# A change to a kernel

A Trainium2 kernel in Tile. Each change is traced through the code before it is run; then its result is given, and at the end why.

## The inputs

From the reference program:

~~~python
D_MODEL = 1024
BATCH = 1
SEQ = 1024
DEPTH = 1
DEC_BATCH = 8
DEC_SEQ = 4
PAST_LEN = 256
PAGE_SIZE = 128
R_HEADS = 8
R_HD = 64
R_WIDTH = R_HEADS * R_HD
LORA_W = 64
LORA_A = 64
SHIFT_COLS = 3 * R_WIDTH + LORA_W + LORA_A
GN_EPS = 64e-5
A_GROUPS = ((128, 1), (512, 4), (2048, 16))
N_GROUPS = 3
A_HEADS = 4
A_HD = 128
A_QKV_W = N_GROUPS * A_HEADS * A_HD
A_WIDTH = A_HEADS * A_HD
N_IN = SHIFT_COLS + R_WIDTH + 3 * A_QKV_W + A_WIDTH + 2 * D_MODEL
ALPHA = (2 * DEPTH) ** 0.25
BETA = (8 * DEPTH) ** -0.25
LN_EPS = 1e-5
NEG = -1e30
kernel_name = "rwkv7_dilated_attn_hybrid_step"
F32 = jnp.float32
_drawn_inputs = setup_inputs
def setup_inputs(seed: int = 0) -> dict:
    key = jax.random.key(seed)
    ks = jax.random.split(key, 32)
    n = lambda i, shape: jax.random.normal(ks[i], shape, F32)
    L = DEPTH
    col_scale = np.ones((N_IN,), np.float32)
    col_scale[2 * R_WIDTH:3 * R_WIDTH] = BETA
    v0 = SHIFT_COLS + R_WIDTH + 2 * A_QKV_W
    col_scale[v0:v0 + A_QKV_W] = BETA
    wb = [min(w, PAST_LEN) for (w, _) in A_GROUPS]
    return {
        "x_prompt": n(0, (BATCH, SEQ, D_MODEL)),
        "x_sample": n(1, (DEC_BATCH, DEC_SEQ, D_MODEL)),
        "cache_kv_g1": n(2, (L, DEC_BATCH, wb[0], 2, A_HEADS, A_HD)),
        "cache_kv_g2": n(3, (L, DEC_BATCH, wb[1], 2, A_HEADS, A_HD)),
        "cache_kv_g3": n(4, (L, DEC_BATCH, wb[2], 2, A_HEADS, A_HD)),
        "state_rwkv_wkv": 0.5 * n(5, (L, DEC_BATCH, R_HEADS, R_HD, R_HD)),
        "state_rwkv_shift": n(6, (L, DEC_BATCH, SHIFT_COLS)),
        "w_in": n(7, (L, D_MODEL, N_IN)) * (D_MODEL ** -0.5) * jnp.asarray(col_scale),
        "b_gate": 0.1 * n(8, (L, 2 * D_MODEL)),
        "mu_shift": jax.random.uniform(ks[9], (L, SHIFT_COLS), F32),
        "w0": jax.random.uniform(ks[10], (L, R_WIDTH), F32, -3.0, 1.0),
        "w_w2": n(11, (L, LORA_W, R_WIDTH)) * (LORA_W ** -0.5),
        "a0": 0.5 * n(12, (L, R_WIDTH)),
        "w_a2": n(13, (L, LORA_A, R_WIDTH)) * (LORA_A ** -0.5),
        "k_k": 0.85 + 0.05 * n(14, (L, R_WIDTH)),
        "k_a": 1.0 + 0.05 * n(15, (L, R_WIDTH)),
        "r_k": 0.1 * n(16, (L, R_HEADS, R_HD)),
        "lnx_g": 1.0 + 0.05 * n(17, (L, R_WIDTH)),
        "lnx_b": 0.02 * n(18, (L, R_WIDTH)),
        "w_oa": n(19, (L, R_WIDTH, D_MODEL)) * (R_WIDTH ** -0.5),
        "w_ob": n(20, (L, A_WIDTH, D_MODEL)) * (A_WIDTH ** -0.5),
        "w_out": n(21, (L, D_MODEL, D_MODEL)) * (D_MODEL ** -0.5) * BETA,
        "ln_g": 1.0 + 0.05 * n(22, (L, D_MODEL)),
        "ln_b": 0.02 * n(23, (L, D_MODEL)),
    }
def setup_inputs(seed=0):
    import zlib
    import numpy as np
    out = dict(_drawn_inputs(seed))
    spreads = {}
    factors = {'cache_kv_g1': 4.056,
     'cache_kv_g2': 6.054,
     'cache_kv_g3': 8.0,
     'b_gate': 8.0,
     'k_k': 13.905,
     'lnx_g': 7.474,
     'lnx_b': 28.673,
     'w_ob': 3.139,
     'ln_b': 2.913,
     'r_k': 3.765}
    for name, (base, spread) in spreads.items():
        noise = np.random.default_rng([zlib.crc32(name.encode()), seed]).standard_normal(out[name].shape)
        drawn = base * np.exp(spread * noise) if base else spread * noise
        out[name] = __import__('jax').numpy.asarray(drawn.astype(out[name].dtype))
    for name, factor in factors.items():
        out[name] = (out[name] * factor).astype(out[name].dtype)
    return out
~~~

## The kernel

This version passes the check below. Parts that the changes do not touch are left out, as marked.

~~~python
import itertools
import math
from contextlib import ExitStack
import numpy as np
import concourse.bass as bass
import concourse.tile as tile
from concourse import mybir
from concourse._compat import with_exitstack
F32 = mybir.dt.float32
F32R = mybir.dt.float32r
I32 = mybir.dt.int32
AF = mybir.ActivationFunctionType
ALU = mybir.AluOpType
AX = mybir.AxisListType
P = 128
D = 1024
KT = D // P
SEQ = 1024
NB = 8
NT = 4
NS = NB * NT
TOK = SEQ + NS
CH = TOK // 3
NCOL = 9344
PJ = 4
PIECE = 3
D_PN, D_KR, D_AT, D_G, D_W, D_INV, D_UP = 0.65, 1.81, 7.0, 0.2, 2.09, 0.9, 14.4
D_PM, D_HOP, D_ST, D_GN, D_IN, D_WU = 0.53, 0.99, 1.54, 12.6, 11.0, 0.48
RS = 8
CDEC = math.exp(-0.5)
ALPHA = 2.0 ** 0.25
SCALE = 1.0 / math.sqrt(128.0)
NEG = -1e30
GN_EPS = 64e-5
LN_EPS = 1e-5
Q0, K0, V0 = 2176, 3712, 5248
ZA0, GR0, GA0 = 6784, 7296, 8320
def _constants():
    r = np.arange(P)
    ident = np.eye(P, dtype=np.float32)
    bones = (r[:, None] // 64 == r[None, :] // 64).astype(np.float32)
    cm = []
# ... lines 43 to 53 left out
    xinit = (np.arange(32)[None, None, :] == 4 * c1 + q).astype(np.float32).reshape(P, 256)
    cst = np.concatenate([ident, bones, cm[0], cm[1], rmask, xinit], 1)
    cst2 = np.concatenate([prev, cur, m3], 1)
    return np.ascontiguousarray(cst, np.float32), np.ascontiguousarray(cst2, np.float32)
def _sample_mask():
    t = np.arange(P)[:, None] % NT
    pos = np.arange(256)[None, :]
    col = [pos[:, :128] >= t, pos % 4 == t, pos[:, :64] // 16 == t]
    new = np.arange(NT)[None, :]
    col += [new <= t, new == t, new == t]
    return np.ascontiguousarray(np.where(np.concatenate(col, 1), 0.0, NEG), np.float32)
CST, CST2 = _constants()
SMASK = _sample_mask()
XI0 = 1024
@with_exitstack
def tile_layer(ctx: ExitStack, tc: tile.TileContext, A: dict, O: list):
    nc = tc.nc
    V, S, G, T, SP = nc.vector, nc.scalar, nc.gpsimd, nc.tensor, nc.sync
    PSUM = bass.MemoryType.PSUM
    cpool = ctx.enter_context(tc.tile_pool(name="cpool", bufs=1))
    xpool = ctx.enter_context(tc.tile_pool(name="xpool", bufs=1))
    wpool = ctx.enter_context(tc.tile_pool(name="wpool", bufs=2))
    pspool = ctx.enter_context(tc.tile_pool(name="pspool", bufs=1, space=PSUM))
    dpool = ctx.enter_context(tc.tile_pool(name="dpool", bufs=1, space=bass.MemoryType.DRAM))
    uid = [0]
    def mk(pool, shape, tag, bufs=None, dt=F32):
        uid[0] += 1
        return pool.tile(list(shape), dt, tag=tag, name=f"{tag}_{uid[0]}", bufs=bufs)
    def ps(tag, cols=512, parts=P):
        pool = pspool if tag == "pj" else pp[0]
        return mk(pool, [parts, cols], tag, {"pj": PJ, "sc": 2, "g": 6 - PJ, "s": 1, "t": 2, "o": 1}[tag])
    ident = mk(cpool, [P, P], "ident")[:]
    def load_x(pool, i):
        n = P if i < 8 else NS
        t = mk(pool, [P, D], "m", 4)
        src = A["x_prompt"][0, i * P : (i + 1) * P, :] if i < 8 else A["x_sample"].rearrange("b t d -> (b t) d")
        SP.dma_start(t[:n, :], src)
        return t
    rw_stack = ctx.enter_context(ExitStack())
    rp = rw_stack.enter_context(tc.tile_pool(name="rp", bufs=1))
    pp = [rw_stack.enter_context(tc.tile_pool(name="pp1", bufs=1, space=PSUM))]
    cst = mk(rp, [P, XI0 - P], "cst")
    bones, rmask = cst[:, 0:128], cst[:, 384:896]
    cmask = cst[:, 128:384].rearrange("p (a b) -> p a b", a=2)
    SP.dma_start(ident, A["cst"][:, 0:P])
    xload = [load_x(rp, i) for i in range(3)]
    prow = mk(rp, [P, P], "so", 1)
# ... lines 101 to 107 left out
    def put_x(i, xt):
        n = P if i < 8 else NS
        sl = slice(i * P, i * P + n)
        for h in range(2):
            b = ps(("g", "sc")[h])
            bv = b.rearrange("p (k t) -> p k t", k=4)[:, :, :n]
            for k in range(4):
                kk = 4 * h + k
                T.transpose(bv[:, k, :], xt[:n, kk * P : (kk + 1) * P], ident[:n, :n])
            hi = xhi[h][:, :, sl]
            S.activation(hi, bv, AF.Copy)
            V.tensor_tensor(xlo[h][:, :, sl], bv, hi.bitcast(F32), ALU.subtract)
    def rsqrt(y, x, t):
        V.tensor_scalar(y.bitcast(I32), x.bitcast(I32), -0.5, float(0x5F3759DF), ALU.mult, ALU.add)
        for _ in range(3):
            V.scalar_tensor_tensor(t, y, -0.5, x, ALU.mult, ALU.mult)
            V.tensor_tensor(t, t, y, ALU.mult)
            V.scalar_tensor_tensor(y, t, 1.5, y, ALU.add, ALU.mult)
    def load_w(src, n=4):
        raw = mk(wpool, [P, n, P], "wraw", 2)
        SP.dma_start(raw[:], src)
        hi = mk(wpool, [P, n, P], "whi", 3, dt=F32R)
        lo = mk(wpool, [P, n, P], "wlo", 3, dt=F32R)
        S.activation(hi[:], raw[:], AF.Copy)
        V.tensor_tensor(lo[:], raw[:], hi.bitcast(F32)[:], ALU.subtract)
        return hi, lo
    def w_cols(c0):
        return A["w_in"][0, :, c0 : c0 + P].rearrange("(k p) c -> p k c", p=P)
    def mm3(out, w, hi, lo, first=True, last=True, part=range(12)):
        for n in part:
            wi, x = ((0, hi), (1, hi), (0, lo))[n // 4]
            T.matmul(out, w[wi][:, n % 4, :], x[:, n % 4, :], start=first and n == 0, stop=last and n == 11)
# ... lines 140 to 152 left out
    def project(c0, consume):
        for _ in project_steps(c0, consume):
            pass
    zd = mk(dpool, [8, P, TOK], "zd")
    def silu(dst):
        def consume(c, b):
            t, t2 = mk(rp, [P, CH], "zt", 2), mk(rp, [P, CH], "zt", 2)
            S.activation(t2[:], b[:], AF.Tanh, scale=0.5)
            V.scalar_tensor_tensor(t[:], t2[:], 1.0, b[:], ALU.add, ALU.mult)
            SP.dma_start(dst[:, c * CH : (c + 1) * CH], t[:])
        return consume
# ... lines 164 to 170 left out
    for c in range(3):
        sl = slice(c * CH, (c + 1) * CH)
        bank = ps("pj", CH)
# ... lines 174 to 176 left out
        if c == 2:
            prm = mk(cpool, [P, 57], "prm")
            b = ps("g")
            T.transpose(b[:, 0:57], prow[0:57, :], ident[:57, :57])
            V.tensor_copy(prm[:], b[:, 0:57])
    srow = mk(rp, [P, P], "so", 1)
# ... lines 183 to 188 left out
    b = ps("g")
    T.transpose(b[:, 0:104], srow[0:104, :], ident[:104, :104])
    V.tensor_copy(shT[:], b[:, 0:104])
    shT = shT.rearrange("p (b s) -> p b s", s=13)
# ... lines 193 to 200 left out
    llo = mk(rp, [P, 512], "llo", dt=F32R)
    S.activation(lhi[:], lraw, AF.Copy)
    V.tensor_tensor(llo[:], lraw, lhi.bitcast(F32)[:], ALU.subtract)
    sM = mk(cpool, [P, 13, NS], "sM")
    zl = mk(cpool, [P, 9, 13], "zl")
    npr = lambda c: CH if c < 2 else SEQ - 2 * CH
    def shifted(s, M):
        mu, om = prm[:, MU + s : MU + s + 1], der[:, OMM + s : OMM + s + 1]
        lst = mk(rp, [P, 2], "lst", 2)
        def consume(c, b):
            n, t0 = npr(c), c * CH
            S.activation(M[:, t0 : t0 + n], b[:, 0:n], AF.Copy, scale=om)
            V.scalar_tensor_tensor(M[:, t0 + 1 : t0 + n], b[:, 0 : n - 1], mu, M[:, t0 + 1 : t0 + n], ALU.mult, ALU.add)
            if c:
                V.scalar_tensor_tensor(M[:, t0 : t0 + 1], lst[:, c - 1 : c], mu, M[:, t0 : t0 + 1], ALU.mult, ALU.add)
            if c < 2:
                V.tensor_copy(lst[:, c : c + 1], b[:, n - 1 : n])
            else:
                bs = b[:, n:CH].rearrange("p (b t) -> p b t", t=NT)
                ms = sM[:, s, :].rearrange("p (b t) -> p b t", t=NT)
                S.activation(sM[:, s, :], b[:, n:CH], AF.Copy, scale=om)
                V.scalar_tensor_tensor(ms[:, :, 1:NT], bs[:, :, 0 : NT - 1], mu, ms[:, :, 1:NT], ALU.mult, ALU.add)
                V.scalar_tensor_tensor(ms[:, :, 0], shT[:, :, s], mu, ms[:, :, 0], ALU.mult, ALU.add)
                V.tensor_copy(zl[:, :, s], b[:, n - 1 : CH : NT])
        return consume
    gd = mk(dpool, [16, P, TOK], "gd")
    yd = mk(dpool, [8, P, TOK], "yd")
    lorh = mk(rp, [P, TOK], "lorh", dt=F32R)
    lorl = mk(rp, [P, TOK], "lorl", dt=F32R)
    lor = mk(rp, [P, D], "m", 4)
    project(1536, shifted(12, lor))
    S.activation(lor[0:64, :], lor[0:64, :], AF.Tanh)
    S.activation(sM[0:64, 12, :], sM[0:64, 12, :], AF.Tanh)
    for src, sl in ((lor[:], slice(0, SEQ)), (sM[:, 12, :], slice(SEQ, TOK))):
        S.activation(lorh[:, sl], src, AF.Copy)
        V.tensor_tensor(lorl[:, sl], src, lorh[:, sl].bitcast(F32), ALU.subtract)
    def lora(outs, sl):
        pairs = ((lhi, lorh), (llo, lorh), (lhi, lorl))
        for n, (w, x) in enumerate(pairs):
            for out, half, j in outs:
                rows = slice(64 * half, 64 * half + 64)
                cols = slice(P * j, P * j + P)
                T.matmul(out, w[rows, cols], x[rows, sl], start=n == 0, stop=n == 2)
    def gate(dst, col):
        def consume(c, b):
            t = mk(rp, [P, CH], "zt", 2)
            S.activation(t[:], b[:], AF.Tanh, scale=0.5, bias=der[:, HB + col : HB + col + 1])
            SP.dma_start(dst[:, c * CH : (c + 1) * CH], t[:])
        return consume
    def unit(j, hf, Mr, Mk, Mv, st, out):
        sl = slice(512 * hf, 512 * hf + 512)
        t_ = lambda tag="t", n=6: mk(rp, [P, 512], tag, n)
        c2p = lambda a: a.rearrange("p (a b c) -> p a b c", a=4, b=2)
        sq = t_()
        S.activation(sq[:], Mk[:, sl], AF.Square, scale=prm[:, KK + j : KK + j + 1])
        pn = ps("g")
        for c2 in range(4):
            T.matmul(pn[:, 2 * c2 : 2 * c2 + 2], sq[:, c2 * P : (c2 + 1) * P], bones[:, 0:P:64], start=True, stop=True)
        yield (0.4, 0.0)
        nt = mk(rp, [P, 24], "nt", 1)
        n2, rn, tn = nt[:, 0:8], nt[:, 8:16], nt[:, 16:24]
        V.tensor_scalar(n2, pn[:, 0:8], 1e-24, None, ALU.max)
        rsqrt(rn, n2, tn)
        rb = t_()
        V.tensor_copy(rb.rearrange("p (a b) -> p a b", a=8), rn.unsqueeze(2).to_broadcast([P, 8, 64]))
        pw, pa = ps("g"), ps("g")
        lora(((pw[:], 0, j), (pa[:], 1, j)), sl)
        yield (1.3, D_PN)
        sg = t_()
        S.activation(sg[:], pw[:], AF.Tanh, scale=0.5, bias=der[:, HW0 + j : HW0 + j + 1])
        ta = t_()
        S.activation(ta[:], pa[:], AF.Tanh, scale=0.5, bias=der[:, HA0 + j : HA0 + j + 1])
        V.tensor_scalar(sg[:], sg[:], 1.0, None, ALU.add)
        lam = t_()
        V.tensor_tensor_scan(lam[:], rmask, sg[:], 0.0, ALU.mult, ALU.add)
        while done["scan"] < 2 * j + hf - 1:
            yield None
        E = mk(rp, [P, 8, 65], "E", 2)
        G.memset(E[:, :, 0:1], 1.0)
        S.activation(E[:, :, 1:65], lam.rearrange("p (a b) -> p a b", a=8), AF.Exp, scale=-0.5 * CDEC)
        Ei = t_()
        S.activation(Ei[:], lam[:], AF.Exp, scale=0.5 * CDEC)
        Ev = E.rearrange("p (a b) c -> p a b c", b=2)
        yield (0.0, D_KR)
        pn = ps("g")
        for c2 in range(4):
            T.transpose(pn[:, c2 * P : (c2 + 1) * P], rb[:, c2 * P : (c2 + 1) * P], ident)
        kkn = t_()
        V.scalar_tensor_tensor(kkn[:], Mk[:, sl], prm[:, KK + j : KK + j + 1], pn[:], ALU.mult, ALU.mult)
        KR = mk(rp, [P, 4, 4, 64], "KR", 2)
        V.tensor_tensor(KR[:, :, 1:3, :], c2p(kkn), Ev[:, :, :, 0:64], ALU.mult)
        V.tensor_tensor(KR[:, :, 0:4:3, :], c2p(Mr[:, sl]), Ev[:, :, :, 1:65], ALU.mult)
        bt = t_()
        V.scalar_tensor_tensor(bt[:], ta[:], 1.0, kkn[:], ALU.add, ALU.mult)
        f2 = t_()
        S.activation(f2[:], ta[:], AF.Identity, scale=der[:, KAH + j : KAH + j + 1], bias=der[:, KA2 + j : KA2 + j + 1])
        k2 = t_()
        V.tensor_tensor(k2[:], Mk[:, sl], f2[:], ALU.mult)
        BK = mk(rp, [P, 4, 4, 64], "BK", 1)
        V.scalar_tensor_tensor(BK[:, :, 1:3, :], c2p(bt), 0.5, c2p(Ei), ALU.mult, ALU.mult)
        V.tensor_tensor(BK[:, :, 0:4:3, :], c2p(k2), c2p(Ei), ALU.mult)
        rk = t_()
        V.scalar_tensor_tensor(rk[:], Mr[:, sl], prm[:, RK + j : RK + j + 1], k2[:], ALU.mult, ALU.mult)
        done["prep"] += 1
        yield (0.45, D_AT)
        AT = mk(rp, [P, 2, 8, P], "AT", 2)
        for h in range(2):
            pA = [ps("g") for e in range(2)]
            for q in range(4):
                c = 4 * h + q
                for e in range(2):
                    rows = slice(64 * e, 64 * e + 64)
                    T.matmul(
                        pA[e][:, q * P : (q + 1) * P],
                        BK[rows, c // 2, 2 * (c % 2) : 2 * (c % 2) + 2, :],
                        KR[rows, c // 2, 2 * (c % 2) : 2 * (c % 2) + 2, :],
                        start=True, stop=True,
                    )
            for e in range(2):
                V.tensor_tensor(
                    AT[:, e, 4 * h : 4 * h + 4, :].rearrange("p (a b) c -> p a b c", b=2),
                    pA[e].rearrange("p (a b c) -> p a b c", a=2, b=2),
                    cmask.unsqueeze(1).to_broadcast([P, 2, 2, P]),
                    ALU.mult,
                )
            yield (1.7, D_G)
        masked.append((j, hf, AT))
        while done["norm"] < 2 * j + hf - 1:
            yield None
        bon = t_("bon", 2)
        pb = ps("g")
        T.matmul(pb[:], bones, rk[:], start=True, stop=True)
        V.tensor_tensor(bon[:], pb[:], Mv[:, sl], ALU.mult)
        yield (0.85, D_G)
        W = mk(rp, [P, 8, P], "W", 2)
        pv = ps("g")
        for c2 in range(4):
            T.transpose(pv[:, c2 * P : (c2 + 1) * P], Mv[:, 512 * hf + c2 * P : 512 * hf + (c2 + 1) * P], ident)
        for p in range(2):
            rows = slice(64 * p, 64 * p + 64)
            S.activation(W[rows, p::2, :], pv[rows, :].rearrange("p (a b) -> p a b", a=4), AF.Copy)
        yield (0.45, D_G)
        BT = mk(rp, [P, 8, P], "BT", 2)
        for h in range(2):
            pt = ps("g")
            for q in range(4):
                c = 4 * h + q
                T.transpose(pt[:, q * P : (q + 1) * P], BK[:, c // 2, 2 * (c % 2) : 2 * (c % 2) + 2, :], ident)
            S.activation(BT[:, 4 * h : 4 * h + 4, :], pt.rearrange("p (a b) -> p a b", a=4), AF.Copy)
            yield (0.45, D_W)
        R0 = mk(rp, [P, 4, P], "R0", 2)
        pr = ps("g")
        for c2 in range(4):
            for e in range(2):
                for p in range(2):
                    u, v = slice(64 * (1 - p), 64 * (1 - p) + 64), slice(64 * p, 64 * p + 64)
                    T.matmul(
                        pr[u, c2 * P + 64 * e : c2 * P + 64 * e + 64], AT[v, e, 2 * c2 + p, u], W[v, 2 * c2 + p, 64 * e : 64 * e + 64],
                        start=True, stop=True,
                    )
        S.activation(R0[:], pr.rearrange("p (a b) -> p a b", a=4), AF.Copy)
        yield (1.0, D_G)
        out.append((j, hf, KR, AT, W, BT, R0, E, bon, st))
    def inverse(j, hf, AT, out):
        Yd = mk(dpool, [2, 2, 2, 4, 32, 32], f"Yd{j}{hf}")
        Xd = mk(dpool, [2, 2, 2, 4, 32, 32], f"Xd{j}{hf}")
        blk = lambda p, b, w: AT[64 * (1 - p) + 32 * b : 64 * (1 - p) + 32 * b + 32, w, p::2, 64 * (1 - p) + 32 * b : 64 * (1 - p) + 32 * b + 32]
        for p in range(2):
            for b in range(2):
                SP.dma_start(Yd[p, b].rearrange("e c j i -> j e c i"), blk(p, b, slice(0, 2)))
        Y = mk(rp, [P, 32, 32], "Y", 1)
        for q in range(4):
            SP.dma_start(Y[32 * q : 32 * q + 32], Yd.rearrange("p b e c j i -> (p b e c) j i"))
        X = mk(rp, [P, 8, 32], "X", 1)
        SP.dma_start(X[:], A["cst"][:, XI0:].rearrange("p (a b) -> p a b", a=8))
        for r in range(31):
            m, n = r // 4 + 1, 31 - r
            tm = mk(rp, [P, 80], "tm", 2)[:, 0 : m * n].rearrange("p (a b) -> p a b", a=m)
            V.tensor_tensor(
                tm, Y[:, r : r + 1, r + 1 : 32].to_broadcast([P, m, n]), X[:, 0:m, r : r + 1].to_broadcast([P, m, n]), ALU.mult
            )
            V.tensor_tensor(X[:, 0:m, r + 1 : 32], X[:, 0:m, r + 1 : 32], tm, ALU.subtract)
            if r % 2:
                yield (0.0, D_INV)
        for q in range(4):
            SP.dma_start(
                Xd.rearrange("p b e c (a q) i -> q (p b e c) a i", q=4)[q],
                X[32 * q : 32 * q + 32],
            )
        out.append((Xd, blk))
    def scan(j, hf, KR, AT, W, BT, R0, E, bon, st, Xd, blk, out):
        T1 = mk(rp, [P, 8, 32], "T1", 1)
        quads = [(p, 64 * (1 - p), n, n // 4, 2 * (n % 4) + p) for p in range(2) for n in range(8)]
        for p in range(2):
            u = 64 * (1 - p)
            for b in (1, 0):
                SP.dma_start(blk(p, b, slice(0, 2)), Xd[p, b].rearrange("e c j i -> j e c i"))
            V.transpose(T1[u : u + 32], AT[u : u + 32, :, p::2, u : u + 32])
        both = [quads[8 * p + n] for n in range(8) for p in range(2)]
        pm = ps("sc")
        for _, u, n, e, c in both:
            T.matmul(
                pm[u + 32 : u + 64, 32 * n : 32 * n + 32], AT[u : u + 32, e, c, u + 32 : u + 64], T1[u : u + 32, n, :],
                start=True, stop=True,
            )
        for p in range(2):
            u = 64 * (1 - p)
            S.activation(T1[u + 32 : u + 64], pm[u + 32 : u + 64, 0:256].rearrange("p (a b) -> p a b", a=8), AF.Copy, scale=-1.0)
        yield (0.5, D_PM)
        pg = ps("sc")
        for _, u, n, e, c in both:
            T.matmul(
                pg[u : u + 32, 32 * n : 32 * n + 32], T1[u + 32 : u + 64, n, :], AT[u + 32 : u + 64, e, c, u + 32 : u + 64],
                start=True, stop=True,
            )
        for p in range(2):
            u = 64 * (1 - p)
            S.activation(
                AT[u : u + 32, :, p::2, u + 32 : u + 64], pg[u : u + 32, 0:256].rearrange("p (a b c) -> p a b c", a=2, b=4), AF.Copy
            )
        yield (0.6, D_PM)
        Ot = mk(rp, [P, 4, P], "Ot", 2)
        for c in range(8):
            p, c2 = c % 2, c // 2
            u, v = slice(64 * (1 - p), 64 * (1 - p) + 64), slice(64 * p, 64 * p + 64)
            S0, S1 = st[c % 2], st[1 - c % 2]
            SD = mk(rp, [P, P], "SD", 1)
            S.activation(SD[:], S0[:], AF.Copy, scale=E[:, c, 64:65])
            pr = ps("sc")
            T.matmul(pr[:, 0:P], KR[:, c2, 2 * p : 2 * p + 2, :], S0[:], start=True, stop=True)
            R = mk(rp, [P, P], "R", 1)
            V.tensor_tensor(R[u], pr[u, 0:P], R0[u, c2, :], ALU.add)
            S.activation(Ot[v, c2, :], pr[v, 0:P], AF.Copy)
            yield (0.2, D_HOP)
            pu = ps("sc")
            for e in range(2):
                T.matmul(pu[u, 64 * e : 64 * e + 64], AT[u, e, c, u], R[u, 64 * e : 64 * e + 64], start=True, stop=True)
            S.activation(W[u, c, :], pu[u, 0:P], AF.Copy, scale=-1.0)
            yield 0.4, D_WU
            pS = ps("sc")
            T.matmul(pS[:, 0:P], BT[:, c, :], W[:, c, :], start=True, stop=True)
            for e in range(2):
                d = slice(64 * e, 64 * e + 64)
                V.scalar_tensor_tensor(S1[d, d], pS[d, d], E[d, c, 64:65], SD[d, d], ALU.mult, ALU.add)
            yield (0.2, D_ST)
        po = ps("g")
        for c in range(8):
            c2, v = c // 2, slice(64 * (c % 2), 64 * (c % 2) + 64)
            for e in range(2):
                T.matmul(
                    po[v, c2 * P + 64 * e : c2 * P + 64 * e + 64], AT[:, e, c, v], W[:, c, 64 * e : 64 * e + 64],
                    start=True, stop=True,
                )
        V.tensor_tensor(Ot[:], Ot[:], po.rearrange("p (a b) -> p a b", a=4), ALU.add)
        yield (2.0, 0.0)
        out.append((j, hf, Ot, bon))
    def norm(j, hf, Ot, bon):
        sl = slice(512 * hf, 512 * hf + 512)
        t_ = lambda tag, n: mk(rp, [P, 512], tag, n)
        Og = Ot.rearrange("p a (b c) -> p (a b) c", b=2)
        m8 = mk(rp, [P, 8], "m8", 1)
        V.tensor_reduce(m8[:], Og, AX.X, ALU.add)
        V.tensor_scalar(m8[:], m8[:], 1.0 / 64.0, None, ALU.mult)
        V.tensor_tensor(Og, Og, m8.unsqueeze(2).to_broadcast([P, 8, 64]), ALU.subtract)
        sq = t_("sz", 2)
        S.activation(sq[:], Ot.rearrange("p a b -> p (a b)"), AF.Square)
        v8 = mk(rp, [P, 8], "v8", 1)
        V.tensor_reduce(v8[:], sq.rearrange("p (a b) -> p a b", a=8), AX.X, ALU.add)
        V.tensor_scalar(v8[:], v8[:], 1.0 / 64.0, GN_EPS, ALU.mult, ALU.add)
        nt = mk(rp, [P, 24], "nt", 1)
        r8 = nt[:, 0:8]
        rsqrt(r8, v8[:], nt[:, 8:16])
        V.tensor_tensor(Og, Og, r8.unsqueeze(2).to_broadcast([P, 8, 64]), ALU.mult)
        yield (0.0, D_GN)
        po = ps("g")
        for c2 in range(4):
            T.transpose(po[:, c2 * P : (c2 + 1) * P], Ot[:, c2, :], ident)
        y = Ot.rearrange("p a b -> p (a b)")
        S.activation(y, po[:], AF.Identity, scale=prm[:, LG + j : LG + j + 1], bias=prm[:, LB + j : LB + j + 1])
        V.tensor_tensor(y, y, bon[:], ALU.add)
        sz = t_("sz", 2)
        SP.dma_start(sz[:], zd[j, :, sl])
        V.tensor_tensor(y, y, sz[:], ALU.mult)
        SP.dma_start(yd[j, :, sl], y)
    def state_out(j, st):
        b = ps("g")
        T.transpose(b[:, 0:P], st[0][:], ident)
        so = mk(rp, [P, P], "so", 1)
        S.activation(so[:], b[:, 0:P], AF.Copy)
        for e in range(2):
            d = slice(64 * e, 64 * e + 64)
            S.dma_start(O[8][0, 0, 2 * j + e], so[d, d])
    fill = [(1664 + P * f, silu(zd[f])) for f in range(1, 4)]
    fill += [(GR0 + P * f, gate(gd[f], f)) for f in range(16)]
    fill += [(ZA0 + P * f, silu(zd[4 + f])) for f in range(4)]
    pbc = lambda o: prm[:, o : o + 4].unsqueeze(2).to_broadcast([P, 4, NS])
    dbc = lambda o: der[:, o : o + 4].unsqueeze(2).to_broadcast([P, 4, NS])
    bns = mk(cpool, [P, 4, NS], "bns")
    vd = mk(dpool, [8, NS, 6, 64], "vd")
    def sample_rows():
        sgs, tas, nS, tS = (mk(rp, [P, 512], "t", 6)[:, 0:P].rearrange("p (a b) -> p a b", a=4) for _ in range(4))
        rS, kS_, vS_ = (sM[:, 4 * i : 4 * i + 4, :] for i in range(3))
        bs = [ps("g") for half in range(2)]
        for j in range(4):
            lora([(bs[half][:, NS * j : NS * j + NS], half, j) for half in range(2)], slice(SEQ, TOK))
        yield 0.6, D_G
        for b, dst, off in ((bs[0], sgs, HW0), (bs[1], tas, HA0)):
            for j in range(4):
                S.activation(dst[:, j, :], b[:, NS * j : NS * j + NS], AF.Tanh, scale=0.5, bias=der[:, off + j : off + j + 1])
        vec = mk(rp, [P, SEQ], "m", 4)[:, 0 : 24 * NS].rearrange("p (a b c) -> p a b c", a=6, b=4)
        V.tensor_scalar(sgs, sgs, 1.0, None, ALU.add)
        S.activation(vec[:, 0], sgs, AF.Exp, scale=-0.5 * CDEC)
        G.tensor_tensor(vec[:, 1], kS_, pbc(KK), ALU.mult)
        G.tensor_tensor(tS, vec[:, 1], vec[:, 1], ALU.mult)
        yield 0.0, 2.0
        b = ps("g")
        T.matmul(b[:, 0:P], bones, tS.rearrange("p a b -> p (a b)"), start=True, stop=True)
        nf = lambda a: a.rearrange("p a b -> p (a b)")
        V.tensor_scalar(nf(nS), b[:, 0:P], 1e-24, None, ALU.max)
        rS2 = mk(rp, [P, 512], "t", 6)
        rsqrt(rS2[:, 0:P], nf(nS), rS2[:, P : 2 * P])
        G.tensor_tensor(vec[:, 1], vec[:, 1], rS2[:, 0:P].rearrange("p (a b) -> p a b", a=4), ALU.mult)
        V.scalar_tensor_tensor(vec[:, 2], tas, 1.0, vec[:, 1], ALU.add, ALU.mult)
        V.tensor_scalar(vec[:, 2], vec[:, 2], 0.5, None, ALU.mult)
        G.tensor_tensor(vec[:, 3], tas, dbc(KAH), ALU.mult)
        G.tensor_tensor(vec[:, 3], vec[:, 3], dbc(KA2), ALU.add)
        G.tensor_tensor(vec[:, 3], vec[:, 3], kS_, ALU.mult)
        G.tensor_copy(vec[:, 4], rS)
        G.tensor_copy(vec[:, 5], vS_)
        G.tensor_tensor(tS, rS, vec[:, 3], ALU.mult)
        G.tensor_tensor(tS, tS, pbc(RK), ALU.mult)
        yield 0.2, 4.0
        b = ps("g")
        T.matmul(b[:, 0:P], bones, tS.rearrange("p a b -> p (a b)"), start=True, stop=True)
        V.tensor_tensor(bns[:], b[:, 0:P].rearrange("p (a b) -> p a b", a=4), vS_, ALU.mult)
        vt = mk(rp, [P, SEQ], "m", 4)[:, 0 : 6 * P].rearrange("p (a b) -> p a b", a=6)
        for h in range(2):
            yield 0.3, 1.0
            b = ps("g")
            for i in range(3):
                T.transpose(b[:, i * P : (i + 1) * P], vec[:, 3 * h + i].rearrange("p a b -> p (a b)"), ident)
            S.activation(vt[:, 3 * h : 3 * h + 3, :], b[:, 0 : 3 * P].rearrange("p (a b) -> p a b", a=3), AF.Copy)
        for hh in range(8):
            src = vt[NS * (hh // 2) : NS * (hh // 2) + NS, :, 64 * (hh % 2) : 64 * (hh % 2) + 64]
            SP.dma_start(vd[hh], src)
        yield 0.3, 1.0
        b = ps("g")
        T.transpose(b[0:117, 0:P], zl.rearrange("p a b -> p (a b)"), ident)
        zo = mk(rp, [P, P], "so", 1)
        V.tensor_copy(zo[0:117, :], b[0:117, 0:P])
        SP.dma_start(O[10][0, 0].rearrange("(a b) -> a b", b=P), zo[0:13, :])
        SP.dma_start(O[11][0].rearrange("s (a b) -> (s a) b", b=P), zo[13:117, :])
    pairs, ready, masked, inv, looped = {}, [], [], [], []
    done = {"unit": 0, "prep": 0, "scan": 0, "inv": 0, "norm": 0}
    def pair_tiles():
        for j in range(4):
            M, st = {}, [mk(rp, [P, P], f"st{i}", 2) for i in range(2)]
            for t in st:
                G.memset(t[:], 0.0)
            for c0, i, o in ((512, 1, 4), (0, 0, 0), (1024, 2, 8)):
                yield (lambda: True) if i == 1 else (lambda: done["prep"] >= 2 * j)
                M[i] = mk(rp, [P, SEQ], "m", 4)
                yield from project_steps(c0 + P * j, shifted(o + j, M[i]), PIECE)
            pairs[j] = M, st
    def products():
        pt = pair_tiles()
        gate_ = next(pt)
        while gate_ or fill:
            if gate_ and gate_():
                for _ in range(6 * PIECE):
                    next(pt)
                    yield
                gate_ = next(pt, None)
            elif fill:
                for _ in project_steps(*fill.pop(0), PIECE):
                    yield
            else:
                yield None
    def units():
        for u in range(8):
            j, hf = u // 2, u % 2
            while j not in pairs:
                yield None
            M, st = pairs[j]
            yield from unit(j, hf, M[0], M[1], M[2], st, ready)
            done["unit"] += 1
        yield from sample_rows()
    def inverses():
        for u in range(8):
            while len(masked) <= u:
                yield None
            yield 0.0, D_IN
            yield from inverse(*masked[u], inv)
            yield 0.0, D_UP
            done["inv"] += 1
    def scans():
        for u in range(8):
            while done["inv"] <= u or done["unit"] <= u:
                yield None
            args = ready[u]
            yield from scan(*args, *inv[u], looped)
            if args[1]:
                state_out(args[0], args[9])
                yield 0.1, 0.0
            done["scan"] += 1
    def norms():
        for u in range(8):
            while done["scan"] <= u:
                yield None
            yield from norm(*looped[u])
            yield 0.45, 0.0
            done["norm"] += 1
    def run_streams():
        now, piece = 0.0, 72 * 0.148 / (6 * PIECE)
        streams, prods = [[0.0, scans()], [0.0, norms()], [0.0, inverses()], [0.0, units()]], products()
        while streams or prods:
            for x in streams:
                if x[0] <= now:
                    r = next(x[1], 0)
                    if r == 0:
                        streams.remove(x)
                        break
                    if r is not None:
                        now += r[0]
                        x[0] = now + r[1]
                        break
            else:
                if prods and next(prods, 0) == 0:
                    prods = None
# ... lines 630 to 633 left out
    stash = ctx.enter_context(tc.tile_pool(name="stash", bufs=1))
    qS, kS, vS = (mk(stash, [P, 4, 3, NS], n) for n in ("qS", "kS", "vS"))
    hd_stack = ctx.enter_context(ExitStack())
    sp = hd_stack.enter_context(tc.tile_pool(name="sp", bufs=1))
    ap = hd_stack.enter_context(tc.tile_pool(name="ap", bufs=1))
    pp[0] = hd_stack.enter_context(tc.tile_pool(name="pp2", bufs=1, space=PSUM))
# ... lines 640 to 643 left out
    def rec_load():
        Ss = mk(sp, [P, 32, 64], "Ss")
        kv = mk(sp, [P, NT, 5, 64], "kv")
        vv = mk(sp, [P, NT, 32], "vv")
        oo = mk(sp, [P, NT, 32], "oo")
        for vh in range(2):
            rows = slice(64 * vh, 64 * vh + 64)
            SP.dma_start(Ss[rows], A["state_rwkv_wkv"][0].rearrange("b h (w v) k -> w h b v k", w=2)[vh])
            SP.dma_start(kv[rows], vd.rearrange("h (b t) i k -> (h b) t i k", t=NT)[:, :, 0:5, :])
            SP.dma_start(vv[rows], vd.rearrange("h (b t) i (w v) -> w (h b) t i v", t=NT, w=2)[vh, :, :, 5, :])
        rec.update(S=Ss, kv=kv, vv=vv, oo=oo)
    def rec_step(t, w):
        Ss, kv, vv, oo = (rec[n] for n in ("S", "kv", "vv", "oo"))
        part = slice(8 * w, 8 * w + 8)
        R = Ss[:, part, :]
# ... lines 659 to 673 left out
    def rec_some(n):
        for x in itertools.islice(rec_ops, n):
            tc.keep_in_program_order(x)
    def rec_out():
# ... lines 678 to 697 left out
        for j in range(4):
            T.transpose(b[:, NS * j : NS * j + NS], og[:, 2 * j : 2 * j + 2, :], ident[0:NS, 0:NS])
        yS = mk(sp, [P, 4, NS], "yS")
        zS = mk(sp, [P, 4, NS], "zS")
# ... lines 702 to 707 left out
    DIL = (1, 4, 16)
    def classes(t, d):
        return t.rearrange("p (c i) -> p c i", c=d)
    def keep(tiles, tag, bufs, d, stash):
        def consume(c, b):
            n, t0 = npr(c), c * CH
            if c == 0:
                tiles[tag] = mk(ap, [P, SEQ], tag, bufs)
            dst = tiles[tag]
            S.activation(
                classes(dst[:], d)[:, :, t0 // d : (t0 + n) // d], b[:, 0:n].rearrange("p (i c) -> p c i", c=d), AF.Copy
            )
            if c == 2:
                V.tensor_copy(stash, b[:, n:CH])
        return consume
    def kv_out(g, h, which, tok, blocks):
        dst = O[2 + 2 * g][0, 0, :, which, h, :]
        if g == 0:
            SP.dma_start(dst, tok[:, 0, :])
        elif g == 1:
            SP.dma_start(dst.rearrange("(i c) e -> i c e", c=4), tok[:, blocks, :])
        else:
            for cl in range(2):
                SP.dma_start(
                    dst.rearrange("(i a c) e -> c i a e", a=8, c=2)[cl], tok[64 * cl : 64 * cl + 64, blocks, :]
                )
    def attend(h, g, qT, kT, vT, ml, os_):
# ... lines 735 to 743 left out
        def values():
            st["Vt"] = mk(ap, [P, 8, P], "Vt", 2)
            st["bt"] = mk(ap, [P, SEQ], "bt", 1)
            st["vs"] = mk(dpool, [SEQ, P], f"vs{g}{h}")
            V.transpose(st["bt"][:], vT[:])
        def values_out():
            bt, vs = st["bt"], st["vs"]
            for i in range(4):
                rows = slice(32 * i, 32 * i + 32)
                S.dma_start(
                    vs[:, rows].rearrange("(j t) x -> t j x", t=32), bt[rows, :].rearrange("t (j x) -> t j x", x=32)
                )
        def values_in():
            S.dma_start(st["Vt"][:], st["vs"].rearrange("(b p) e -> p b e", p=P))
            kv_out(g, h, 1, st["Vt"][:, 7:8, :] if g == 0 else st["Vt"], (None, slice(1, 8, 2), slice(0, 8))[g])
        def old_keys():
            st["bt"] = mk(ap, [P, SEQ], "bt", 1)
            w = len(kb) * P
            src = kT.rearrange("p (b x) -> p b x", b=8)[:, kb[0] : 8 : kb[1] - kb[0] if len(kb) > 1 else 1, :]
            V.transpose(st["bt"][:, 0:w].rearrange("p (b x) -> p b x", x=P), src)
        def old_keys_out():
            n, w = (4, 4, 2)[g], len(kb) * P
            dst = O[2 + 2 * g][0, 0, :, 0, h, :].rearrange("(j t c) e -> t c j e", t=32, j=n)
            for i in range(4):
                rows = slice(32 * i, 32 * i + 32)
                S.dma_start(dst[:, :, :, rows], st["bt"][rows, 0:w].rearrange("t (c j x) -> t c j x", j=n, x=32))
        def scores(blocks):
# ... lines 771 to 779 left out
            for i, n, r in parts:
                T.matmul(r, qT[:, i * P : (i + 1) * P], kT[:, keys[i][0] * P : keys[i][0] * P + n], start=True, stop=True)
            for i, n, r in parts:
                V.tensor_tensor_reduce(
                    out=Sm[:, i, 0:n], in0=r, in1=m3 if g == 2 else m12[:, 256 - n : 256], scale=1.0,
                    scalar=NEG, op0=ALU.add, op1=ALU.max, accum_out=ml[:, g, 0, i : i + 1],
                )
            nm = mk(ap, [P, 4], "nm", 2)
            V.tensor_scalar(nm[:, 0 : len(blocks)], ml[:, g, 0, blocks[0] : blocks[-1] + 1], -SCALE, None, ALU.mult)
            for x, i in enumerate(blocks):
                n = P * len(keys[i])
                S.activation(
                    Sm[:, i, 0:n], Sm[:, i, 0:n], AF.Exp, scale=SCALE, bias=nm[:, x : x + 1], accum_out=ml[:, g, 1, i : i + 1]
                )
        pieces = [(i, m, ks[m]) for i, ks in enumerate(keys) for m in range(len(ks))]
        def turn(x):
            part = pieces[x : x + 4]
            b = ps("t")
            for n, (i, m, _) in enumerate(part):
                T.transpose(b[:, n * P : (n + 1) * P], st["Sm"][:, i, m * P : (m + 1) * P], ident)
            PT = mk(ap, [P, 512], "PT", 2)
            w = len(part) * P
            if (x // 4) % 2:
                S.activation(PT[:, 0:w], b[:, 0:w], AF.Copy)
            else:
                V.tensor_copy(PT[:, 0:w], b[:, 0:w])
            st["PT", x] = PT
        def weigh(x):
            PT = st["PT", x]
            for n, (i, m, kb_) in enumerate(pieces[x : x + 4]):
# ... lines 810 to 818 left out
                if i % 4 == 3 and m == len(keys[i]) - 1:
                    S.activation(o[:, (i // 4) * 512 : (i // 4 + 1) * 512], po[:], AF.Copy)
        def both(f, g_):
            return lambda: (f(), g_())
        n = 4 if g == 2 else 2
        sc = [(lambda i: lambda: scores(list(range(i, i + n))))(i) for i in range(0, 8, n)]
        steps += [values, sc[0], values_out, sc[1], values_in] + sc[2:] + [old_keys]
        xs = list(range(0, len(pieces), 4))
        last = old_keys_out
# ... lines 828 to 867 left out
    def s_scores(h, g, Sa, sm):
# ... lines 869 to 872 left out
        def turn(u, q):
            if q == 0:
                st["c"] = cache_keys(g, h, u)
            kt = mk(sp, [P, 512], "KT", 2)
            V.transpose(kt[:, 0 : 4 * rows], st["c"][:, 4 * q : 4 * q + 4, :].rearrange("p b n -> p (b n)"))
            st["kt"] = kt
        def score(u, q):
            if u == 0 and q == 0:
                st["b"] = ps("s")
            kt = st["kt"]
            nb = 4 * rows // n
            for i in range(nb):
                bb = 4 * u + nb * q + i
                s_, r = bb // 4, slice(32 * (bb % 4), 32 * (bb % 4) + 32)
                T.matmul(
                    st["b"][r, s_ * n : s_ * n + n], qS[:, h, g, :], kt[:, i * n : i * n + n],
                    start=True, stop=True, tile_position=(0, r.start),
                )
        def mask():
            if g == 0:
                Sa[0] = mk(sp, [P, 2, 460], "Sa")
            V.tensor_tensor_reduce(
                out=Sa[0][:, :, off : off + n], in0=st["b"][:, 0 : 2 * n].rearrange("p (s n) -> p s n", s=2),
                in1=smask[:, off : off + n].unsqueeze(1).to_broadcast([P, 2, n]), scale=1.0,
                scalar=NEG, op0=ALU.add, op1=ALU.max, accum_out=sm[:, g : g + 1],
            )
        def new():
            b = ps("s")
            for bb in range(NB):
                s_, r = bb // 4, slice(32 * (bb % 4), 32 * (bb % 4) + 32)
                for gg in range(3):
                    T.matmul(
                        b[r, 12 * s_ + 4 * gg : 12 * s_ + 4 * gg + 4], qS[:, h, gg, :], kS[:, h, gg, 4 * bb : 4 * bb + 4],
                        start=True, stop=True, tile_position=(0, r.start),
                    )
            V.tensor_tensor_reduce(
                out=Sa[0][:, :, 448:460], in0=b[:, 0:24].rearrange("p (s n) -> p s n", s=2),
                in1=smask[:, 448:460].unsqueeze(1).to_broadcast([P, 2, 12]), scale=1.0,
                scalar=NEG, op0=ALU.add, op1=ALU.max, accum_out=sm[:, 3:4],
            )
            V.tensor_reduce(sm[:, 4:5], sm[:, 0:4], AX.X, ALU.max)
            V.tensor_scalar(sm[:, 4:5], sm[:, 4:5], -SCALE, None, ALU.mult)
            for s_ in range(2):
                S.activation(Sa[0][:, s_], Sa[0][:, s_], AF.Exp, scale=SCALE, bias=sm[:, 4:5], accum_out=sm[:, 5 + s_ : 6 + s_])
            V.reciprocal(sm[:, 5:7], sm[:, 5:7])
        steps, last = [], None
# ... lines 919 to 927 left out
    def s_values(h, Sa, sm):
        st = {}
        def turn_new():
            kvn = st["kvn"] = mk(sp, [96, 2, P], "kvn", 1)
            b = ps("t")
            for i, src in enumerate((kS, vS)):
                T.transpose(b[0:96, i * P : (i + 1) * P], src[:, h], ident)
            S.activation(kvn[:], b[0:96, 0 : 2 * P].rearrange("p (a b) -> p a b", a=2), AF.Copy)
            for g in range(3):
                SP.dma_start(O[3 + 2 * g][0].rearrange("b t w h e -> (b t) w h e")[:, :, h, :], kvn[32 * g : 32 * g + 32])
            c = st["c3"] = cache(2, 1, h, 0)
            for g in range(3):
                for t in range(NT):
                    SP.dma_start(c[64 + 4 * g + t : 65 + 4 * g + t], kvn[32 * g + t : 32 * g + 32 : NT, 1, :])
        def turn(s_):
            if s_ == 0:
                st["PT"] = [mk(sp, [P, 512], "KT", 2).rearrange("p (a b) -> p a b", a=4) for _ in range(2)]
            PT = st["PT"][s_]
            b = ps("t")
            for i in range(4):
                w = min(P, 460 - i * P)
                T.transpose(b[0:w, i * P : (i + 1) * P], Sa[0][:, s_, i * P : i * P + w], ident)
            if s_:
                V.tensor_copy(PT[:, 0:3], b[:, 0:384].rearrange("p (a b) -> p a b", a=3))
                V.tensor_copy(PT[0:76, 3], b[0:76, 384:512])
            else:
                S.activation(PT[:, 0:3], b[:, 0:384].rearrange("p (a b) -> p a b", a=3), AF.Copy)
                S.activation(PT[0:76, 3], b[0:76, 384:512], AF.Copy)
        def pv(bb, i, v, first, last):
            s_, r = bb // 4, slice(32 * (bb % 4), 32 * (bb % 4) + 32)
            n = v.shape[0]
            T.matmul(st["po"][s_][r, 0:P], st["PT"][s_][0:n, i, r], v, start=first, stop=last, tile_position=(0, r.start))
        def pv0():
            st["po"] = [ps("o"), ps("s")]
            c = cache(0, 1, h, 0)
            for bb in range(NB):
                pv(bb, 0, c[:, bb, :], True, False)
        def pv1(u):
            c = cache(1, 1, h, u)
            for a in range(2):
                for bb in range(4 * u, 4 * u + 4):
                    pv(bb, 1 + a, c[:, 2 * (bb % 4) + a, :], False, False)
        def pv2():
            c = st["c3"]
            for bb in range(NB):
                pv(bb, 3, c[0:76, bb, :], False, True)
            on = st["on"] = mk(sp, [P, 2, P], "son", 1)
            for s_ in range(2):
                V.tensor_scalar(on[:, s_], st["po"][s_][:, 0:P], sm[:, 5 + s_ : 6 + s_], None, ALU.mult)
        def out():
            b = ps("t")
            for s_ in range(2):
                T.transpose(b[:, s_ * P : (s_ + 1) * P], st["on"][:, s_], ident)
            zs = mk(sp, [P, 2, NS], "zs", 1)
            SP.dma_start(zs[:, 0], zd[4 + h, :, SEQ:TOK])
            sb = lambda a: a.rearrange("p (s b t) -> p s b t", s=2, b=4)
            own = b[:, 0:288].rearrange("p (s b x) -> p s b x", s=2, b=4)[:, :, :, 0:NT]
            V.tensor_tensor(sb(zs[:, 1]), own, sb(zs[:, 0]), ALU.mult)
            SP.dma_start(yd[4 + h, :, SEQ:TOK], zs[:, 1])
        return [turn_new, lambda: turn(0), lambda: turn(1), pv0, lambda: pv1(0), lambda: pv1(1), pv2, out]
    def stats(h, g, ml, N):
        if g == 0:
            b = ps("t")
            T.transpose(b[0:16, 0:P], ml[:, 0].rearrange("p s b -> p (s b)"), ident)
            mt = mk(ap, [16, P], "mt", 2)
            S.activation(mt[:], b[0:16, 0:P], AF.Copy)
            for s_ in range(2):
                SP.dma_start(N[:, s_, 0, :], mt[8 * s_ : 8 * s_ + 8, :].rearrange("b (w x) -> b w x", x=16))
# ... lines 996 to 1007 left out
    def combine(h, N, os_):
        M = mk(ap, [64, 16], "nM", 1)
# ... lines 1010 to 1012 left out
        V.tensor_tensor(E3[:], N[:, 0], M.unsqueeze(1).to_broadcast([64, 3, 16]), ALU.subtract)
        S.activation(E3[:], E3[:], AF.Exp, scale=SCALE)
        V.tensor_tensor(N[:, 1], N[:, 1], E3[:], ALU.mult)
        V.tensor_tensor(M[:], N[:, 1, 0, :], N[:, 1, 1, :], ALU.add)
# ... lines 1017 to 1036 left out
    def interleave(products, slots):
        done = 0
        total = len(steps)
        for n, _ in enumerate(products):
            while steps and done < (n + 1) * total // slots:
                steps.pop(0)()
                done += 1
            rec_some(1)
    def in_turn(*gens):
        for g in gens:
            yield from g
    rec_load()
    for h in range(4):
        ml = mk(ap, [P, 3, 2, 8], "ml", 2)
        N = mk(ap, [64, 2, 3, 16], "N", 2)
# ... lines 1052 to 1080 left out
    def split(raw, hi, lo):
        S.activation(hi, raw, AF.Copy)
        V.tensor_tensor(lo, raw, hi.bitcast(F32), ALU.subtract)
    def load_y(b, hi, lo, stage, n):
        for t0 in range(0, TOK, n):
            m = min(n, TOK - t0)
            raw = stage()[:, :, 0:m]
            SP.dma_start(raw, yd[4 * b : 4 * b + 4, :, t0 : t0 + m].rearrange("k p t -> p k t"))
            split(raw, hi[:, :, t0 : t0 + m], lo[:, :, t0 : t0 + m])
# ... lines 1090 to 1116 left out
    op = ctx.enter_context(tc.tile_pool(name="op", bufs=1, reuse_waits="tile"))
# ... lines 1118 to 1136 left out
    CUT = 704
# ... lines 1138 to 1168 left out
_INS = ["x_prompt", "x_sample", "cache_kv_g1", "cache_kv_g2", "cache_kv_g3", "state_rwkv_wkv", "state_rwkv_shift",
        "w_in", "b_gate", "mu_shift", "w0", "w_w2", "a0", "w_a2", "k_k", "k_a", "r_k", "lnx_g", "lnx_b",
        "w_oa", "w_ob", "w_out", "ln_g", "ln_b"]
_KV = [(1, 1, 128, 2, 4, 128), (1, NB, NT, 2, 4, 128), (1, 1, 512, 2, 4, 128), (1, NB, NT, 2, 4, 128),
       (1, 1, SEQ, 2, 4, 128), (1, NB, NT, 2, 4, 128)]
_OUTS = [(1, SEQ, D), (NB, NT, D)] + _KV + [(1, 1, 8, 64, 64), (1, NB, 8, 64, 64), (1, 1, 1664), (1, NB, 1664)]
def kernel(**inputs):
# ... lines 1176 to 1181 left out
    ins = {
        n: nc.dram_tensor(f"in_{n}_dram", a.shape, mybir.dt.from_np(a.dtype), kind="ExternalInput").ap() for n, a in data.items()
    }
    outs = [nc.dram_tensor(f"out_{i}_dram", s, F32, kind="ExternalOutput").ap() for i, s in enumerate(_OUTS)]
# ... lines 1186 to 1190 left out
~~~

## The check

Each version is built for the chip and then run in the instruction-level simulator with its race detector on. The run must end, and the outputs must be finite and agree with the reference within bounds. A version can fail by a data race, a semaphore race, a deadlock, NaN or inf, wrong values, a read of memory that it has not written, or a refusal by the build. The simulator fills memory that was never written with NaN and refuses most reads of bytes that still belong to an earlier tile. Tile gives a tile its slot at its first write; tiles of one tag take their slots in the order in which the code first writes them, while other ready work may be reordered; a deadlock over slots is found when the kernel is built. The race detector takes semaphore waits and drains, with what follows from them, as order. Queue order serves between TensorE's matmuls and transposes, except in the row-tile case below; on another engine it does not order a compute instruction's write after an earlier compute instruction's read, whatever the distance. It also counts as data races, when nothing orders them, two engines on one PSUM bank and 32-partition quadrant, reads included; two matmuls from different row tiles of one tiling mode into one bank and quadrant; and two Pool instructions in which different Q7 cores both read or both write the same 16 partitions, the cores being counted from each operand's start partition. A wait on an engine's compute instruction covers its earlier compute instructions. Most reads of SBUF or PSUM bytes last written under another tensor's name are refused, padding included.

## Change 1, to the kernel above

~~~diff
--- before.py
+++ after.py
@@ -397,6 +397,13 @@
                 SP.dma_start(blk(p, b, slice(0, 2)), Xd[p, b].rearrange("e c j i -> j e c i"))
             V.transpose(T1[u : u + 32], AT[u : u + 32, :, p::2, u : u + 32])
         both = [quads[8 * p + n] for n in range(8) for p in range(2)]
+        pk = ps("sc")
+        for c2 in range(4):
+            T.transpose(pk[:, c2 * P : (c2 + 1) * P], KR[:, c2, 1:3, :], ident)
+        kT = mk(rp, [P, 4, P], "t", 6)
+        for p in range(2):
+            u, v = slice(64 * (1 - p), 64 * (1 - p) + 64), slice(64 * p, 64 * p + 64)
+            S.activation(kT[u], pk[v, :].rearrange("p (a b) -> p a b", a=4), AF.Copy)
         pm = ps("sc")
         for _, u, n, e, c in both:
             T.matmul(
@@ -419,6 +426,25 @@
                 AT[u : u + 32, :, p::2, u + 32 : u + 64], pg[u : u + 32, 0:256].rearrange("p (a b c) -> p a b c", a=2, b=4), AF.Copy
             )
         yield (0.6, D_PM)
+        chunks = [(c // 2, c % 2, e) for c2 in range(4) for e in range(2) for c in (2 * c2, 2 * c2 + 1)]
+        pk = ps("sc")
+        for c2, p, e in chunks:
+            u = slice(64 * (1 - p), 64 * (1 - p) + 64)
+            T.matmul(
+                pk[64 * e : 64 * e + 64, c2 * P + 64 * p : c2 * P + 64 * p + 64],
+                kT[u, c2, 64 * e : 64 * e + 64], AT[u, e, 2 * c2 + p, u], start=True, stop=True,
+            )
+        S.activation(KR[:, :, 1:3, :], pk.rearrange("p (a b c) -> p a b c", a=4, b=2), AF.Copy, scale=-1.0)
+        yield (1.3, 0.0)
+        pu = ps("sc")
+        for c2, p, e in chunks:
+            u = slice(64 * (1 - p), 64 * (1 - p) + 64)
+            T.matmul(
+                pu[u, c2 * P + 64 * e : c2 * P + 64 * e + 64],
+                AT[u, e, 2 * c2 + p, u], R0[u, c2, 64 * e : 64 * e + 64], start=True, stop=True,
+            )
+        S.activation(R0[:], pu.rearrange("p (a b) -> p a b", a=4), AF.Copy, scale=-1.0)
+        yield (1.3, D_PM)
         Ot = mk(rp, [P, 4, P], "Ot", 2)
         for c in range(8):
             p, c2 = c % 2, c // 2
@@ -428,15 +454,9 @@
             S.activation(SD[:], S0[:], AF.Copy, scale=E[:, c, 64:65])
             pr = ps("sc")
             T.matmul(pr[:, 0:P], KR[:, c2, 2 * p : 2 * p + 2, :], S0[:], start=True, stop=True)
-            R = mk(rp, [P, P], "R", 1)
-            V.tensor_tensor(R[u], pr[u, 0:P], R0[u, c2, :], ALU.add)
+            V.tensor_tensor(W[u, c, :], pr[u, 0:P], R0[u, c2, :], ALU.add)
             S.activation(Ot[v, c2, :], pr[v, 0:P], AF.Copy)
             yield (0.2, D_HOP)
-            pu = ps("sc")
-            for e in range(2):
-                T.matmul(pu[u, 64 * e : 64 * e + 64], AT[u, e, c, u], R[u, 64 * e : 64 * e + 64], start=True, stop=True)
-            S.activation(W[u, c, :], pu[u, 0:P], AF.Copy, scale=-1.0)
-            yield 0.4, D_WU
             pS = ps("sc")
             T.matmul(pS[:, 0:P], BT[:, c, :], W[:, c, :], start=True, stop=True)
             for e in range(2):
~~~

### Trace

1. The hunks, all in `scan`.
- Hunk 1 adds a PSUM tile `pk` (tag "sc", 2 slots, [128, 512] fp32, one bank), four transposes of `KR[:, c2, 1:3, :]`, an SBUF tile `kT` [128, 4, 128] under tag "t" with 6 slots, and two ScalarE copies `kT[u] <- pk[v, :]`.
- Hunk 2 adds a second `pk` ("sc") with 16 matmuls of `kT` against `AT`, copied with scale -1 over `KR[:, :, 1:3, :]`, and `pu` ("sc") with 16 matmuls of `AT` against `R0`, copied with scale -1 over `R0`.
- Hunk 3 drops tile `R`, the per-chunk `pu` matmuls, their copy and one yield. The add now writes `W[u, c, :]` directly.

2. Algebra. Does the folded form equal the old one? The old form was W[u] = -Aᵀ(KRᵀ S0 + R0), with A = `AT[u, e, c, u]` indexed [s, t].
- Columns u of `KR[:, c2, 2p:2p+2, :]`: for p=0, slots 0,1 and u = 64..127 give slot 1. For p=1, slots 2,3 and u = 0..63 give slot 2. These are the `kkn` slots, so slot 1+p belongs to chunk 2·c2+p.
- The transpose puts slot 1 tokens on partitions 0..63 (v for p=0) and slot 2 tokens on 64..127 (v for p=1). The copy moves them to u, so `kT[u, c2, ch]` holds chunk 2·c2+p by token.
- The matmul gives out[ch, t] = Σ_s kT[s, ch]·A[s, t] at partitions 64e.., columns c2·128+64p. The rearrange a=4, b=2 sends b=p to slot 1+p, negated.
- `S0` is memset to 0 and written only at `S1[d, d]`, so it is block diagonal and head e's columns see head e's channels only. Then `pr[u]` = -AᵀKᵀS0 and `R0` = -AᵀR0, which sum to the old W[u].
- Slots 0 and 3, which feed `Ot[v]`, are untouched. The values agree.

3. Writers before first reads. The first `pk` is fully written by four transposes of 128 columns. `kT` is written on both halves. The second `pk` and `pu` each get c2 0..3 × e 0..1 × p 0..1, which covers 128 partitions × 512 columns. `AT[u, e, c, u]` is completed by the `pg` copy, earlier in program order. `W[u, c, :]` is written before the `pS` matmul reads it. No read meets unwritten bytes.

4. Operand legality. The copy `kT[u] <- pk[v, :]` reads 64 partitions from one start and writes them at the other, each through dim 0, on ScalarE, which may read PSUM. In the new matmuls both SBUF operands start at u. The changed add has one PSUM input and one SBUF input. No new pool tag appears: `kT` is 2 KiB per partition like the other "t" tiles, and tag "R" goes away, so no space sum is needed.

5. Accumulation bits. Every new matmul has `start=True, stop=True`. The Trainium skill, "PSUM — Partial Sum Buffer", states that such a matmul clears written-bits and leaves data, so neighbouring blocks in the bank keep their results.

6. Row tiles in the second `pk`. The Trainium skill, "TensorE: Matmul & The Clock Gate", states that the row tile comes from the start partition of the SBUF operands and the column tile from the output's start partition. `chunks` runs, for c2=0: (0,0,0), (0,1,0), (0,0,1), (0,1,1).
- Trip 1: p=0, e=0. Operands on 64..127, row tile 64. Output `pk[0:64, 0:64]`, quadrants 0 and 1.
- Trip 2: p=1, e=0. Operands on 0..63, row tile 0. Output `pk[0:64, 64:128]`, quadrants 0 and 1 again, same bank.
- Trips 3 and 4: e=1, output partitions 64..127, row tile 64 then row tile 0.
- Middle, c2=2: columns 256..319 from row 64, then 320..383 from row 0, same partitions.
- Last pair: `pk[64:128, 384:448]` from row 64, `pk[64:128, 448:512]` from row 0.

All are 64×64 matmuls, one tiling mode. The output partition follows e and the row tile follows p.

7. Does anything order trip 2 after trip 1? They are back to back on TensorE, write disjoint columns of one tile and share no data. Trip 2 may carry a wait on ScalarE for its inputs (`kT[0:64]`, the p=1 `pg` copy). Those copies come before trip 1 in program order and do not depend on it, so that wait orders nothing about trip 1. Tile gives these two TensorE instructions queue order only, and the check does not accept queue order across row tiles of one tiling mode in one bank and quadrant. The PSUM page states that different row tiles may not reach one bank at the same time and that such a pair in one bank and quadrant raised the collision error at 4 or more columns; these write 64. The pair is a bank-and-quadrant conflict.

8. How do the other 64-row loops differ? In `unit`, `pr[u, ...]` takes operands from v, so each row tile owns one partition half. `pA = [ps("g") for e in range(2)]` gives each row tile its own bank. In `scan`, `pm` and `pg` tie output partitions to u. The new `pu[u, ...]` has operands at u and output at u: row 64 writes quadrants 2 and 3, row 0 writes quadrants 0 and 1. That loop is clean, and only the second `pk` mixes row tiles.

9. Slots of "sc". The order is `pk`, `pm`, `pg`, `pk`, `pu`, then `pr`, `pS` per chunk. Each tile's readers depend only on earlier tiles: `pg` needs `pm`'s copy, and the second `pk` needs the first `pk`'s and `pg`'s copies. At most two are needed together, and every reader is written before the next yield.

10. Slots of "t". Can a seventh live tile block? `kT` lives across the yields after `pm` and `pg`. In `unit`, the live sets at yields are `rb`; then during `while done["scan"] < 2 * j + hf - 1` the tiles `rb`, `ta`, `lam`; then `rb`, `ta`, `Ei`; then `rk`, until the `pb` matmul reads it. The peak is the step after `D_KR`: `ta`, `Ei`, `kkn`, `bt`, `f2`, `k2`. With `kT` held that is 6 besides `rb`, which its transposes free. `bt` is freed by the `BK` write and `f2` by `k2`, before `rk` needs a slot. The same-tag write order follows the code. `sample_rows` holds `sgs`, `tas`, `nS`, `tS`, `rS2`, five, plus `kT`, six. This is tight. A build deadlock is possible but does not follow from the counts.

11. Overwrites and removed waits. `KR` slots 1:3 are rewritten after the transposes that read them, and `R0` after the `pu` matmuls; both are write-after-read pairs across engines that Tile tracks. The removed block took with it the chain `R` → `pu` → `W[u]`. The `pS` matmul now waits on the VectorE write of `W[u, c, :]`. VectorE and ScalarE read different halves of `pr`. `project_steps` and the loop tail of `run_streams` are left out, and nothing here rests on them.

12. Weighing. Values, coverage and operands check out. The slot pressure on "t" is a possible build-time fault that the counts do not establish. The row-tile conflict of steps 6 and 7 is present on every schedule, from the first two matmuls of the second `pk` in the first `scan`. The forecast is a data race on that PSUM bank, quadrants 0 and 1.

Verdict before the run: it fails with a data race (chance of passing: 5 in 100).

### Result

The version failed with a data race.

~~~text
PsumBankConflict: PSUM bank conflict (core 0): PE WRITE(sc_282_1676) and the earlier PE WRITE(sc_282_1676) both use PSUM bank 6, partitions 0-31, and nothing orders them: the earlier instruction is PE instruction #909 and engine PE is only synchronized with PE instructions through #904. PSUM collision: two Tensor Engine matmuls from different row tiles (stationary operands at SBUF partitions 64 and 0, tiling mode 64x64) write the same PSUM bank quadrant (partitions 0-63 and 0-63) without ordering. The PE array runs different row tiles of one tiling mode concurrently; on trn2 this is NRT error 1004 (PSUM_COLLISION) at 4 or more fp32 columns per matmul and silently wrong sums at 1-2 columns.
Prior Instruction I-1677 :  PE Matmult wait:S[Activation_49]>=106 out=[dt.float32@sc_282_1676_set:[[512, 64], [1, 64]]] in=[dt.float32@AT_152_976_set+131136:[[2048, 64], [1, 64]], dt.float32@t_279_1627_set+32768:[[512, 64], [1, 64]]] start_tensor_calc=True stop_tensor_calc=True tile_size=(64, 64) tile_position=(64, 0) 
Current Instruction I-1678 :  PE Matmult wait:S[Activation_49]>=107 out=[dt.float32@sc_282_1676_set+64:[[512, 64], [1, 64]]] in=[dt.float32@AT_152_976_set+128:[[2048, 64], [1, 64]], dt.float32@t_279_1627_set:[[512, 64], [1, 64]]] start_tensor_calc=True stop_tensor_calc=True tile_size=(64, 64) tile_position=(0, 0) 
~~~

## Trying a fix

Steps 6 and 7 found this fault. Instructions I-1677 and I-1678 are the first pair of the second `pk` loop, tile `sc_282_1676`, bank 6, row tiles 64 and 0. A repair must give each `p` its own bank, because the contraction rows fix `p` and the channels fix `e`.

~~~diff
--- before.py
+++ after.py
@@ -428,12 +428,13 @@
         yield (0.6, D_PM)
         chunks = [(c // 2, c % 2, e) for c2 in range(4) for e in range(2) for c in (2 * c2, 2 * c2 + 1)]
-        pk = ps("sc")
+        pk = [ps("sc") for p in range(2)]
         for c2, p, e in chunks:
             u = slice(64 * (1 - p), 64 * (1 - p) + 64)
             T.matmul(
-                pk[64 * e : 64 * e + 64, c2 * P + 64 * p : c2 * P + 64 * p + 64],
+                pk[p][64 * e : 64 * e + 64, 64 * c2 : 64 * c2 + 64],
                 kT[u, c2, 64 * e : 64 * e + 64], AT[u, e, 2 * c2 + p, u], start=True, stop=True,
             )
-        S.activation(KR[:, :, 1:3, :], pk.rearrange("p (a b c) -> p a b c", a=4, b=2), AF.Copy, scale=-1.0)
+        for p in range(2):
+            S.activation(KR[:, :, 1 + p, :], pk[p][:, 0:256].rearrange("p (a b) -> p a b", a=4), AF.Copy, scale=-1.0)
         yield (1.3, 0.0)
         pu = ps("sc")
~~~

Each bank now receives eight matmuls from one row tile, filling the 256 columns that its copy reads into slot `1 + p`. The two tiles take both "sc" slots; `pm` and `pg` are released by earlier ScalarE copies, and `pu` waits for the copy of the first new tile, so no cycle forms. Slot pressure on "t" is unchanged, and the failing version had already built. Remaining risk is a later ordering fault or rounding that the first fault hid. Chance of passing: 88 in 100.

The patched version passed the check.

The run confirms the separate banks and the split copy; the patched version was not run on a chip. The patch cures the fault and keeps the whole change. It gives up an overlap: `pu` now reuses the first new tile's slot, so its matmuls wait for that tile's copy. The try's "A repair must give each `p` its own bank" is too strong: one bank would also serve with a real wait between the row tiles.

## Why change 1 failed

The rule is in the Trainium skill, "PSUM — Partial Sum Buffer": different row tiles must not reach one bank at once, and such a pair in one bank and quadrant raised error 1004 at 4 or more columns. These write 64, so a chip would be harmed as well. The removed per-chunk `pu[u, ...]` matmuls were protected because operands and output both sat at u, as in the new `pu` loop.

The trace in hindsight. Steps 6 and 7 decided it, and they hold. Step 10 miscounts: "The peak is the step after `D_KR`: `ta`, `Ei`, `kkn`, `bt`, `f2`, `k2`. With `kT` held that is 6 besides `rb`". Six named tiles plus `kT` make 7, but the six are never live together: `kkn` is last read by the write of `bt` and `ta` by that of `f2`, both before `k2` is written, so `Ei`, `bt`, `f2`, `k2` and `kT` make 5. Its five for `sample_rows` likewise counts `sgs`, which the `Exp` into `vec[:, 0]` reads last, before `tS`, `nS` and `rS2` are written. Its deadlock doubt is settled: the failing version had been built before it ran, and the patched version passes with `kT` still under tag "t" with 6 slots.

To carry over. When a change adds matmuls whose operands start at different partitions on different trips, here 64 and 0, list each trip's row tile, bank and output quadrants. Different row tiles of one tiling mode need separate PSUM tiles, disjoint quadrants, or a real wait or an explicit drain between them; disjoint columns do not separate them.
